# A change to a kernel

A Trainium2 kernel in raw Bass. Each change is traced through the code before it is run; then its result is given, and at the end why.

## The inputs

From the reference program:

~~~python
D_MODEL = 2048
BATCH = 1
SEQ = 256
DEPTH = 1
EPS = 1e-6
BLOCK = 128
NEG_INF = -1e30
MLA_HEADS = 8
MLA_NOPE = 128
MLA_ROPE = 64
MLA_V = 128
MLA_Q_RANK = 512
MLA_KV_RANK = 256
MLA_QK = MLA_NOPE + MLA_ROPE
ROPE_THETA = 10000.0
SWA_HEADS = 16
SWA_KV_HEADS = 2
SWA_HD = 64
SWA_GROUP = SWA_HEADS // SWA_KV_HEADS
WINDOW = 128
N_BUCKETS = 32
MAX_DISTANCE = 128
PEER_HEADS = 8
PEER_NKEYS = 128
PEER_N = PEER_NKEYS * PEER_NKEYS
PEER_DQ = 256
PEER_TOPK = 16
PEER_CHUNK = 64
MLA_OUT = MLA_HEADS * MLA_V
SWA_OUT = SWA_HEADS * SWA_HD
MIX_WIDTH = MLA_OUT + SWA_OUT
IN_SPLITS = (MLA_Q_RANK, MLA_KV_RANK, MLA_ROPE, SWA_HEADS * SWA_HD, SWA_KV_HEADS * SWA_HD, SWA_KV_HEADS * SWA_HD)
IN_COLS = sum(IN_SPLITS)
GRID_W = 64
DA_HEADS = 4
DA_HEAD_DIM = 128
DA_WIDTH = DA_HEADS * 2 * DA_HEAD_DIM
Q_BLOCK = 128
NA_HEADS = 8
NA_HEAD_DIM = 128
NA_WIDTH = NA_HEADS * NA_HEAD_DIM
NA_KH_MAX = 8
NA_KW = 16
D_FF = 4 * D_MODEL
N_BRANCHES = 2
IN_COLS_2 = sum(IN_SPLITS_2)
def setup_inputs(seed=0):
    out = dict(first_inputs(seed))
    for name, value in second_inputs(seed + 1).items():
        if name != "x":
            out[name + "_2"] = value
    return out
def setup_inputs(seed=0):
    import zlib
    import numpy as np
    out = dict(_drawn_inputs(seed))
    spreads = {}
    factors = {'swa_sinks': 2.759, 'lam_k1_2': 64.0, 'na_rpb_2': 4.796, 'lam_k2_2': 3.724}
    for name, (base, spread) in spreads.items():
        noise = np.random.default_rng([zlib.crc32(name.encode()), seed]).standard_normal(out[name].shape)
        drawn = base * np.exp(spread * noise) if base else spread * noise
        out[name] = __import__('jax').numpy.asarray(drawn.astype(out[name].dtype))
    for name, factor in factors.items():
        out[name] = (out[name] * factor).astype(out[name].dtype)
    return out
~~~

## The kernel

This version passes the check below. Parts that the changes do not touch are left out, as marked.

~~~python
import numpy as np
NPIECE = 1024
def threshold_rows():
    import math
    thr = [float(b) for b in range(17)]
    for j in range(1, 16):
        thr.append(float(math.ceil(16.0 * 8.0 ** (j / 16.0) - 1e-9)))
    thr[0] = -3.0e38
    return np.array(thr, np.float32)
def constants():
    p = np.arange(128)
    c = np.zeros((128, 882), np.float32)
# ... lines 13 to 30 left out
def build(nc, D, out):
    import math
    import concourse.bass as bass
    from concourse import mybir
    from contextlib import ExitStack
# ... lines 36 to 42 stand in the diff
            return ctx.enter_context(nc.sbuf_tensor(name, shape, dt))
        sems = {}
        def sem(name):
            if name not in sems:
                sems[name] = ctx.enter_context(nc.semaphore(name))
            return sems[name]
# ... lines 49 to 51 left out
        AA = sb("AA", [128, 16, 2, 256], f32r)
        AH, AL = AA[:, :, 0, :], AA[:, :, 1, :]
        BB = sb("BB", [128, 16, 2, 256], f32r)
        BH, BL = BB[:, :, 0, :], BB[:, :, 1, :]
        R = sb("R", [128, 2, 2048])
        Y = sb("Y", [128, 2, 2048])
# ... lines 58 to 60 left out
        C = sb("C", [128, 882])
        GC = sb("GC", [128, 92])
# ... lines 63 to 66 left out
        PS = ctx.enter_context(nc.psum_tensor("PS", [128, 8, 512], f32))
        banks = [PS[:, i, :] for i in range(8)]
        ident, causal, upper, token = C[:, 0:128], C[:, 128:256], C[:, 256:384], C[:, 384:386]
# ... lines 70 to 75 left out
        def bf(ap):
            return ap.bitcast(f32)
        def row2(a, n, src):
            return src[:, a:a + n].rearrange("p (t n) -> p t n", t=2)
        def hl(buf, k0=0):
# ... lines 81 to 138 left out
        order = []
# ... lines 140 to 176 left out
        def walk(steps):
            count, latest, passed = {}, {}, {}
            def go(step, *a):
                if step in steps:
                    steps[step](*a)
            def up(engine, name):
                count[name] = count.get(name, 0) + 1
                latest[engine] = (sem(name), count[name])
                return latest[engine]
# ... lines 186 to 196 left out
            def fresh(engine, *toks):
                need = {}
                for s, v in flat(toks):
                    if v > max(passed.get((engine, s.name), 0), need.get(s.name, (s, 0))[1]):
                        need[s.name] = (s, v)
                for name, (s, v) in need.items():
                    passed[engine, name] = v
                return list(need.values())
            def everyone():
                return list(latest.values())
# ... lines 207 to 211 left out
                return ST[:, a:a + n]
            class Slots:
                def __init__(self, items, toks=()):
                    self.free = [(i, list(toks)) for i in items]
# ... lines 216 to 221 stand in the diff
                        tasks.remove(g)
                for _ in range(n_idle):
                    if idle and next(idle[0], 1) == 1:
                        idle.pop(0)
            def take(slots):
                while not slots.free:
                    step()
                return slots.free.pop(0)
            def wait_for(slots):
                while not slots.free:
                    yield
                return slots.free.pop(0)
# ... lines 234 to 240 left out
            def pipelined(units, depth, at_once=1, every=1, newest=False):
                active, n = [], 0
                units = list(units)
# ... lines 244 to 252 left out
            misc = Slots([4, 5, 6, 7])
# ... lines 254 to 268 left out
            def split_held():
                while low_held:
                    go("split_lo", low_held.pop(0))
                    up("DVE", "lo_split")
            def ensure_split(i, hold=False):
                while n_split[0] <= min(i, len(order) - 1):
                    n = n_split[0]
                    while n_load[0] <= min(n + NR - 1, len(order) - 1):
                        go("load_piece", n_load[0])
                        n_load[0] += 1
                    go("split_hi", n)
                    up("ACT", "hi_split")
                    low_held.append(n)
                    if not hold:
                        split_held()
                    n_split[0] += 1
# ... lines 285 to 290 left out
            def used_up(hold=False):
                last = up("PE", "piece_used")
                if at[0] < len(order):
                    ensure_split(at[0] + NH - 2, hold)
                return last
            def gemm(name, first, kts, lh, ll, ltok, step_idle=1, hold=0, mid=False, lead=LEAD, low_late=False):
                pair, free = take(accs)
                b = [banks[2 * pair], banks[2 * pair + 1]]
                n = kts // 2
                for c in range(n):
                    while len(ltok) < (min(c + lead, n) if c >= hold else c + 1):
                        step(0)
                    i, low = piece(name, first + c, hold=low_late)
                    high = fresh("PE", (s_hi, i + 1))
                    if mid:
                        go("mm", i, b, c, n, lh, ll, high, low, fresh("PE", ltok[c], free), (0,))
                        step(step_idle)
                        split_held()
                        go("mm", i, b, c, n, lh, ll, [], [], [], (1,))
                    else:
                        go("mm", i, b, c, n, lh, ll, high, low, fresh("PE", ltok[c], free))
                    last = used_up(low_late and not mid)
                    if c < n - 1:
# ... lines 314 to 320 stand in the diff
                for c in range(n - 3):
                    while len(ltok) < min(c + LEAD, n):
                        step(0)
                    i, low = piece(name, first + c)
                    go("mm", i, b, c, n, lh, ll, fresh("PE", (s_hi, i + 1)), low, fresh("PE", ltok[c], free))
                    used_up()
                    step()
                while len(ltok) < n:
                    step(0)
                held = [(piece(name, first + c, n - 1 - c), c) for c in range(n - 3, n)]
                for t in range(2):
                    go("mm_rows", [(i, c, split if t == 0 else []) for (i, split), c in held], t, b, n, lh, ll,
                       fresh("PE", ltok, free))
                    if t == 0:
                        last = up("PE", "rows_done")
# ... lines 336 to 342 stand in the diff
            def gemm_wide(name, units, both, toks, post, lead=2):
                taken = [take(accs) for _ in units]
                for c in range(4):
                    while len(toks) < min(2 * c + lead, 8):
                        step(0)
                    for n, (u, (pair, free)) in enumerate(zip(units, taken)):
# ... lines 349 to 355 stand in the diff
                        elif n < len(units):
                            step()
            def transposed(srcs, bank, *toks):
                go("transpose", srcs, bank, fresh("PE", toks))
                return up("PE", "transposed")
            def trans_split(src, kts, hi, lo, gcol, toks, free, done, pause=True):
                for k0 in range(0, kts, 2):
                    bank, bfree = yield from wait_for(misc)
                    tk = transposed([src(k0 + i, t) for i in range(2) for t in range(2)], bank, toks, bfree)
                    if pause:
                        yield
                    g = None if gcol is None else [gcol(k0), gcol(k0 + 1)]
                    wa = fresh("ACT", tk, free)
                    th = up("ACT", "x_hi")
                    wv = fresh("DVE", th, free)
                    go("x_split", bank, hi(k0, 2), lo(k0, 2), g, wa, wv)
                    low = up("DVE", "x_lo")
                    misc.give(bank, low)
                    done.append(low)
# ... lines 375 to 379 left out
            def norm_part(ssp, F, toks):
                s, part = stat(2), stat(2)
                go("norm_part", ssp, s, part, F, fresh("DVE", toks))
                return part, up("DVE", "norm_part")
            def norm_row(ss, F, r, part, toks):
                go("norm_row", ss, F, r, part, fresh("DVE", toks))
                return up("DVE", "row_root")
            def late_stat(ssp, F, toks, delay):
                ss, r, box = stat(2), stat(2), []
                def later():
# ... lines 390 to 395 left out
            def late_squares(src, junk, F, toks, delay):
                ss, r, box = stat(2), stat(2), []
                def later():
# ... lines 399 to 432 left out
            def rope(x, U, H, c, s, toks, room=None):
                go("rope", x, U, H, c, s, TMP if room is None else room, fresh("DVE", toks, latest["DVE"]))
                return up("DVE", "roped")
            def evac2(pair, b, last, dst, *toks, r=None):
# ... lines 437 to 442 left out
            def attend(scores, U, nk, scale, sink, pslots, blocks, pv, finish, combine=None, per_head=None, added=None, slack=0):
                bank, bfree = yield from wait_for(misc)
                tk = scores(bank, bfree)
# ... lines 446 to 475 left out
                bank, bfree = yield from wait_for(misc)
                tk = transposed([ps[:, 128 * n:128 * n + 128] for n in range(blocks)], bank, te, bfree)
# ... lines 478 to 489 left out
                bank, bfree = yield from wait_for(misc)
                tk = pv(bank, PTb[:, pt, :], [tc, bfree])
# ... lines 492 to 533 left out
            nA = []
# ... lines 535 to 547 left out
            def bias_gen():
                t2, tk, t_sel = {}, {}, {}
# ... lines 550 to 578 left out
                for n in range(8):
                    looked[n], bfree = yield from wait_for(misc)
# ... lines 581 to 614 left out
            def k_side(te=te):
# ... lines 616 to 625 left out
                for k in range(2):
                    bank, bfree = yield from wait_for(misc)
                    tk = transposed([pad[:, t, k, d] for d in range(2) for t in range(2)], bank, tn, bfree)
# ... lines 629 to 638 left out
            def kpe_side(bank=bank, last=last):
# ... lines 640 to 644 left out
                bank, bfree = yield from wait_for(misc)
                go("kpe_turn", half, bank, fresh("PE", tc, bfree))
                tk = up("PE", "kpe_turned")
# ... lines 648 to 656 left out
            def q_side(ts, te, j):
# ... lines 658 to 661 left out
                for k0 in (0, 2):
                    bank, bfree = yield from wait_for(misc)
                    tk = transposed([ts[:, t, 128 * (k0 + i):128 * (k0 + i) + 128] for i in range(2) for t in range(2)],
# ... lines 665 to 679 left out
            def swa_unit(t, h0):
                U = 2 if t else 4
# ... lines 682 to 832 left out
            def mla_unit(t, h0):
                U = 2 if t else 4
# ... lines 835 to 932 left out
            def sub_scores(c):
                i, split = piece("sub_keys", c)
                for q4 in range(2):
                    for t in range(2):
# ... lines 937 to 940 left out
                        tk = used_up() if end else up("PE", "sub_scores")
# ... lines 942 to 1015 left out
            def q_post(u, pair, last):
                qi, qfree = take(q_slots)
                go("q_low", qi, pair, fresh("ACT", last, qfree))
                tl = up("ACT", "q_low")
# ... lines 1020 to 1023 left out
                th = up("ACT", "q_hi")
# ... lines 1025 to 1033 left out
            def row_of_r2(start=everything):
# ... lines 1035 to 1038 left out
                bank, bfree = yield from wait_for(misc)
                tk = transposed([half[:, 128 * t:128 * t + 128] for t in range(2)], bank, a, bfree)
# ... lines 1041 to 1049 left out
            def u_post(u, pair, last):
                ti, tfree = take(sum_slots)
                go("gelu_low", ti, pair, fresh("ACT", last, tfree, t_row))
                tl = up("ACT", "gelu_low")
# ... lines 1054 to 1056 left out
                def later():
# ... lines 1058 to 1074 left out
            def prepare(sc):
                free = vdone.get(sc - 2)
                done = wB[sc] = []
                gated, high = {}, {}
# ... lines 1079 to 1106 left out
            nA, r_ready = [], []
            for sc in range(16):
# ... lines 1109 to 1113 left out
                for j in range(4):
# ... lines 1115 to 1117 left out
                    if sc == 15:
                        t_R = t_R + out_r
# ... lines 1120 to 1125 left out
            everything = everyone()
# ... lines 1127 to 1146 left out
            def qk_post(pair, b, last, name, dst, j, turn, mul):
                ts, free = take(rows)
                te = evac2(pair, b, last, lambda t: ts[:, t, :], free, t_r3, r=r3)
                def later():
# ... lines 1151 to 1160 left out
                    for k0 in (0, 2):
                        bank, bfree = yield from wait_for(misc)
                        tk = transposed([ts[:, t, 128 * (k0 + i):128 * (k0 + i) + 128] for i in range(2) for t in range(2)],
# ... lines 1164 to 1190 left out
            def na_unit(h):
# ... lines 1192 to 1204 left out
                def masked_first():
# ... lines 1206 to 1208 left out
                    yield from attend(scores, 2, 256, 1.0, None, pslots, 4, pv, finish,
                                      added=(lambda u: nbs[h % 2][:, 256 * u:256 * u + 256].rearrange("p (s k) -> p s k", s=2),
# ... lines 1211 to 1267 left out
            nC = []
# ... lines 1269 to 1284 left out
            branch_read = last
            everything = everyone()
            go("load_post", "post_mix", fresh("POOL", everything))
            t_gw = landing("post_landed")
            n_sq = [0]
            t_sq = []
            def square(x, acc, toks, scale=1.0):
                wa = fresh("ACT", toks, latest["ACT"])
                go("junk_square", junks[n_sq[0] % 4], x, acc, scale, wa)
                n_sq[0] += 1
                return up("ACT", "junk_square")
            def weigh(j, ty, t_gw, ssy):
                c = slice(512 * j, 512 * j + 512)
                for t in range(2):
                    a = square(Y[:, t, c], ssy[:, t, j:j + 1], [ty, everything, t_r4], r4[:, t:t + 1])
                    t_sq.append(a)
                    go("scaled_gain", Y[:, t, c], Y[:, t, c], c, r4[:, t:t + 1], fresh("DVE", a, t_gw))
# ... lines 1302 to 1308 stand in the diff
                        wa = fresh("ACT", tk, branch_read)
                        th = up("ACT", "x_hi")
                        wv = fresh("DVE", th, branch_read)
# ... lines 1312 to 1318 stand in the diff
                        a.append(up("DVE", "post_add"))
                    ready.append(a)
                    turned.append([])
                    for k0 in (4 * j, 4 * j + 2):
                        bank, bfree = yield from wait_for(misc)
# ... lines 1324 to 1333 stand in the diff
                while len(turned) < 8:
                    yield
                for j in range(4):
                    for t in range(2):
                        t_R.append(square(R[:, t, 512 * j:512 * j + 512], ssr[:, t, j:j + 1], ready[j]))
                    yield
                go("norm_stat", ssr, ss4, 2048, r4, fresh("DVE", t_R))
# ... lines 1341 to 1344 left out
            ssy = stat(8).rearrange("p (t c) -> p t c", t=2)
            t_gain, row_ends, r_mix = [], [], stat(2)
            def weighed_rows(j):
                c = slice(512 * j, 512 * j + 512)
# ... lines 1349 to 1359 stand in the diff
                    for t in range(2):
# ... lines 1361 to 1369 stand in the diff
            up_free = everything
            t_R = []
            go("load_post", "post_mlp", fresh("POOL", everything))
            t_gw = landing("post_landed")
            z_slots = Slots(range(4), everything)
            wB, vdone = {s: [] for s in range(8)}, {}
            ss4, r4, t_r4 = stat(2), stat(2), []
            tasks.append(mlp_squares(r_ready, nA))
            def up_post(u, pair, last):
                zi, zfree = take(z_slots)
                go("up_low", zi, pair, fresh("ACT", last, zfree))
                tl = up("ACT", "up_low")
                go("up_sum", zi, pair, fresh("DVE", tl))
# ... lines 1383 to 1385 left out
                def later():
# ... lines 1387 to 1392 left out
                    th = up("ACT", "square_hi")
# ... lines 1394 to 1427 left out
            for s in range(9):
# ... lines 1429 to 1435 left out
                for j in range(4):
                    if d == 7 and j == 3:
                        part, t_part = norm_part(ssy[:, :, 0:3], 2048, t_sq[-6:])
# ... lines 1439 to 1454 left out
        def tensor_program(e):
            def mm(outp, l, r, start, stop):
                return e.matmul(outp, l, r, start=start, stop=stop)
            def consts(wpe, wact=(), wdve=()):
                for mark in wpe:
                    e.wait_ge(*mark)
            def gemm_piece(i, b, c, n, lh, ll, high, low, free, kks=(0, 1)):
# ... lines 1462 to 1477 left out
                for kk in kks:
                    kt = 2 * c + kk
                    w = slice(512 * kk, 512 * kk + 512)
                    for t in range(2):
                        a = slice(128 * t, 128 * t + 128)
                        last = mm(b[t][:, :], lh[:, kt, a], wlo[:, s, w], False, kt == 2 * n - 1)
                if kks[-1] == 1:
                    last.then_inc(s_used, 1)
            def gemm_rows(held, t, b, n, lh, ll, free):
                for mark in free:
                    e.wait_ge(*mark)
                a = slice(128 * t, 128 * t + 128)
                for i, c, split in held:
                    s = i % NH
                    for mark in split:
                        e.wait_ge(*mark)
                    for kk in range(2):
                        kt = 2 * c + kk
                        w = slice(512 * kk, 512 * kk + 512)
                        mm(b[t][:, :], lh[:, kt, a], whi[:, s, w], False, False)
                        high = mm(b[t][:, :], ll[:, kt, a], whi[:, s, w], False, False)
                        last = mm(b[t][:, :], lh[:, kt, a], wlo[:, s, w], False, kt == 2 * n - 1)
                    if t == 1:
                        high.then_inc(s_hi_used, 1)
# ... lines 1502 to 1514 stand in the diff
                        w = slice(256 * kk + 128 * m, 256 * kk + 128 * m + 128)
                        last = mm(b[m][:, :], whi[:, s, w], x, kt == 0, False)
                last.then_inc(s_hi_used, 1)
                for mark in low:
                    e.wait_ge(*mark)
                for kk in range(4):
                    kt = 4 * c + kk
                    for m in range(2):
# ... lines 1523 to 1528 stand in the diff
                for n, s in enumerate(srcs):
                    last = e.transpose(banks[bank][:, 128 * n:128 * n + 128], s, ident)
                last.then_inc(sem("transposed"), 1)
            def bias_mm(bank, slot, parts, ready):
                for mark in ready:
                    e.wait_ge(*mark)
                for k in range(8):
                    for i, part in enumerate(parts):
                        last = mm(banks[bank][:, 64 * k:64 * k + 64], OH[slot][:, k, :], part, i == 0, i == 2)
                last.then_inc(sem("bias_looked_up"), 1)
            def kpe_mm(i, bank, split, free):
# ... lines 1540 to 1544 left out
                o = banks[bank][0:64, 0:256]
                for kt in range(16):
                    w = slice(64 * kt, 64 * kt + 64)
                    mm(o, whi[:, s, w], AH[:, kt, :], kt == 0, False)
                    high = mm(o, whi[:, s, w], AL[:, kt, :], False, False)
                    last = mm(o, wlo[:, s, w], AH[:, kt, :], False, kt == 15)
                high.then_inc(s_hi_used, 1)
# ... lines 1552 to 1601 left out
            def sub_scores(i, c, q4, t, bank, end, split, ready):
# ... lines 1603 to 1607 left out
                for m in range(4):
# ... lines 1609 to 1613 left out
                    high = mm(o, AL[:, hp, a], whi[:, s, w], False, False)
                    last = mm(o, AH[:, hp, a], wlo[:, s, w], False, True)
                if end:
                    high.then_inc(s_hi_used, 1)
                last.then_inc(s_used if end else sem("sub_scores"), 1)
            def da_scores(bank, h, t, ready):
                for mark in ready:
                    e.wait_ge(*mark)
                for c in range(2):
                    last = mm(banks[bank][:, 256 * c:256 * c + 256], QA[:, 2 * h + c, 128 * t:128 * t + 128],
                              KA[:, 2 * h + c, :], True, True)
                last.then_inc(sem("scores"), 1)
            def da_pv(bank, pt, h, ready):
                for mark in ready:
                    e.wait_ge(*mark)
                for kb in range(2):
                    last = mm(banks[bank][:, 0:256], pt[:, 128 * kb:128 * kb + 128],
                              VA[:, kb, 256 * h:256 * h + 256], kb == 0, kb == 1)
                last.then_inc(sem("weighed"), 1)
            def na_scores(bank, h, ready):
                for mark in ready:
                    e.wait_ge(*mark)
                for t in range(2):
                    last = mm(banks[bank][:, 256 * t:256 * t + 256], QN[:, h, 128 * t:128 * t + 128], KN[:, h, :], True, True)
                last.then_inc(sem("scores"), 1)
            def na_pv(bank, pt, h, ready):
                for mark in ready:
                    e.wait_ge(*mark)
                for t in range(2):
                    for kb in range(2):
                        last = mm(banks[bank][:, 128 * t:128 * t + 128],
# ... lines 1645 to 1651 stand in the diff
        def scalar_program(e):
            def act(o, x, func, name, **kw):
                e.activation(o, x, func, **kw).then_inc(sem(name), 1)
            def consts(wpe, wact, wdve):
                for mark in wact:
                    e.wait_ge(*mark)
            def prime(s):
                e.wait_ge(sem("prime"), 1)
                e.activation(s[:, 1:2], s[:, 0:1], ACT.Copy)
            def split_hi(n):
# ... lines 1662 to 1665 left out
                e.activation(whi[:, n % NH, :], raw[:, n % NR, :], ACT.Copy).then_inc(s_hi, 1)
            def x_square(j, ssx, landed, _):
                c = slice(512 * j, 512 * j + 512)
                for mark in landed:
                    e.wait_ge(*mark)
                act(Y[:, 0, c], R[:, 0, c], ACT.Square, "x_square_a", accum_out=ssx[:, 0, j:j + 1])
            def x_split(bank, hi, lo, g, ready, _):
                for mark in ready:
                    e.wait_ge(*mark)
                b = banks[bank][:, :].rearrange("p (k n) -> p k n", k=2)
                if g is None:
                    act(hi, b, ACT.Copy, "x_hi")
                else:
                    e.activation(hi[:, 0:1, :], b[:, 0:1, :], ACT.Copy, scale=g[0])
                    act(hi[:, 1:2, :], b[:, 1:2, :], ACT.Copy, "x_hi", scale=g[1])
            def row_squares(s0, s1, j0, j1, ss, F, r, ready, _, __):
# ... lines 1682 to 1684 left out
            def group_squares(x, t, ss, ready):
                for mark in ready:
                    e.wait_ge(*mark)
                act(TMP[:, :], x[:, t, :], ACT.Square, "group_square", accum_out=ss[:, t:t + 1])
            def head_square(tmp, x, ready):
# ... lines 1690 to 1695 stand in the diff
                act(d0, b[0][:, :], ACT.Copy, "out_a", scale=1.0 if r is None else r[:, 0:1])
            def row_exp(s, U, nk, ps, nm, sm, scale, per_head, ready):
                for mark in ready:
                    e.wait_ge(*mark)
                for u in range(U):
                    last = e.activation(ps[:, u * nk:(u + 1) * nk], s[:, u * nk:(u + 1) * nk], ACT.Exp,
                                        bias=nm[:, u:u + 1], scale=scale if per_head is None else per_head[:, u:u + 1],
                                        accum_out=sm[:, u:u + 1])
                last.then_inc(sem("row_exp"), 1)
# ... lines 1705 to 1708 left out
            def copy_pt(pt, bank, blocks, ready):
                for mark in ready:
                    e.wait_ge(*mark)
                act(PTb[:, pt, 0:128 * blocks], banks[bank][:, 0:128 * blocks], ACT.Copy, "pt_a")
# ... lines 1713 to 1754 left out
            def sub_out(c, q4, t, bank, r, ready):
# ... lines 1756 to 1758 left out
                act(SC[:, t, h0:h0 + 4, :], banks[bank][:, :].rearrange("p (h n) -> p h n", h=4), ACT.Copy, "sub_out",
                    scale=r[:, t:t + 1])
# ... lines 1761 to 1787 left out
            def cols(dst, bank, mul, ready):
                for mark in ready:
                    e.wait_ge(*mark)
                act(dst, banks[bank][:, :].rearrange("p (k n) -> p k n", k=2), ACT.Copy, "cols", scale=mul)
            def da_out(bank, h, t, ready):
                for mark in ready:
                    e.wait_ge(*mark)
                act(QA[:, 2 * h:2 * h + 2, 128 * t:128 * t + 128],
                    banks[bank][:, 0:256].rearrange("p (c n) -> p c n", c=2), ACT.Copy, "da_out")
            def gate_sigmoid(j, b, r, ready):
                for mark in ready:
                    e.wait_ge(*mark)
                e.activation(gate[j][:, 0, :], b[0][:, :], ACT.Sigmoid, scale=r[:, 0:1])
                act(gate[j][:, 1, :], b[1][:, :], ACT.Sigmoid, "gate_sigmoid", scale=r[:, 1:2])
            def junk_square(junk, x, acc, scale, ready):
                for mark in ready:
                    e.wait_ge(*mark)
                act(junk, x, ACT.Square, "junk_square", scale=scale, accum_out=acc)
            def up_low(zi, pair, ready):
                for mark in ready:
                    e.wait_ge(*mark)
                act(zs[zi].rearrange("p (m n) -> p m n", m=2), PS[:, 2 * pair:2 * pair + 2, 256:512], ACT.Copy, "up_low")
            def square_hi(zi, k, ready):
                for mark in ready:
# ... lines 1812 to 1818 stand in the diff
                  "gelu": gelu, "r2_row": r2_row, "gelu_low": gelu_low,
                  "expert_hi": expert_hi, "lam_exp": lam_exp, "cols": cols, "da_out": da_out,
                  "gate_sigmoid": gate_sigmoid,
                  "junk_square": junk_square, "up_low": up_low, "square_hi": square_hi})
        def vector_program(e):
            at, turn = [0], [0]
# ... lines 1825 to 1827 left out
            def root(ss, n, F, y, mul=1.0, plus=None):
                w = RT[:, turn[0] % 2, 0:2 * n].rearrange("p (a n) -> p a n", a=2)
                turn[0] += 1
                x, a = [w[:, i, :] for i in range(2)]
                first = mul * 9.0 / 64.0
# ... lines 1833 to 1837 left out
                then(e.tensor_scalar(y.bitcast(i32), x.bitcast(i32), -0.5,
                                     1597463007.0 - 1.0e5 + math.log2(first) * 2.0 ** 23, ALU.mult, ALU.add))
# ... lines 1840 to 1851 left out
            def consts(wpe, wact, wdve):
                for mark in wdve:
                    e.wait_ge(*mark)
            def split_lo(n):
# ... lines 1856 to 1858 left out
                e.tensor_tensor(wlo[:, n % NH, :], raw[:, n % NR, :], bf(whi[:, n % NH, :]), ALU.subtract).then_inc(s_lo, 1)
# ... lines 1860 to 1871 left out
            def norm_part(ssp, s, part, F, ready):
# ... lines 1873 to 1876 left out
                e.tensor_scalar(part, s, 1.0 / F, 1e-6, ALU.mult, ALU.add).then_inc(sem("norm_part"), 1)
            def norm_row(ss, F, r, part, ready):
                for mark in ready:
                    e.wait_ge(*mark)
                root(ss, 1, F, r, 1.0, part).then_inc(sem("row_root"), 1)
# ... lines 1882 to 1890 left out
            def x_split(bank, hi, lo, g, _, ready):
# ... lines 1892 to 1894 left out
                if g is None:
                    e.tensor_tensor(lo, b, bf(hi), ALU.subtract).then_inc(sem("x_lo"), 1)
                else:
# ... lines 1898 to 1900 left out
                    last.then_inc(sem("x_lo"), 1)
            def head_sum(tmp, U, ss, ready):
# ... lines 1903 to 1905 left out
            def head_root(ss, U, L, mul, r, ready):
                for mark in ready:
                    e.wait_ge(*mark)
                root(ss, 2 * U, L, r, mul).then_inc(sem("head_root"), 1)
            def head_scale(x, U, L, r, ready):
# ... lines 1911 to 1914 left out
            def rope(x, U, H, c, s, room, ready):
# ... lines 1916 to 1922 left out
                for i in range(2):
                    e.tensor_tensor(a[:, :, i, :], x[:, :, i, :], cb, ALU.mult)
                    last = e.tensor_tensor(b[:, :, i, :], x[:, :, 1 - i, :], sn, ALU.mult)
                then(last)
# ... lines 1927 to 1932 stand in the diff
                if r is None:
                    e.tensor_copy(d1, b[1][:, :]).then_inc(sem("out_v"), 1)
                else:
                    e.tensor_scalar(d1, b[1][:, :], r[:, 1:2], None, ALU.mult).then_inc(sem("out_v"), 1)
            def row_max(bank, U, nk, m, nm, sink, scale, per_head, ready):
                for mark in ready:
                    e.wait_ge(*mark)
                then(e.tensor_reduce(m, banks[bank][:, 0:U * nk].rearrange("p (u k) -> p u k", u=U), AX.X, ALU.max))
# ... lines 1941 to 1944 left out
                if per_head is None:
                    last = e.tensor_scalar(nm, m, -scale, None, ALU.mult)
# ... lines 1947 to 1949 left out
            def biased_max(bank, U, nk, added, ps, m, nm, sink, ready):
# ... lines 1951 to 1962 left out
            def sink_gap(es, sink, m, ready):
                for mark in ready:
                    e.wait_ge(*mark)
                e.tensor_tensor(es, sink, m, ALU.subtract).then_inc(sem("sink_gap"), 1)
# ... lines 1967 to 1973 left out
            def copy_pt(pt, bank, blocks, ready):
                for mark in ready:
                    e.wait_ge(*mark)
                e.tensor_copy(PTb[:, pt, 0:128 * blocks], banks[bank][:, 0:128 * blocks]).then_inc(sem("pt_v"), 1)
# ... lines 1978 to 2016 left out
            def angles(pf, ready):
# ... lines 2018 to 2031 left out
                for bits in (8, 19, 30, None):
                    if bits is None:
                        part = rest
                    else:
                        part = math.floor(rest * 2.0 ** (bits - 3)) / 2.0 ** (bits - 3)
# ... lines 2037 to 2121 left out
            def q_lo(u, qi, ready):
# ... lines 2123 to 2125 left out
                e.tensor_tensor(AL[:, k, :], qsum[qi].rearrange("p (m n) -> p m n", m=2), bf(AH[:, k, :]),
                                ALU.subtract).then_inc(sem("q_lo"), 1)
# ... lines 2128 to 2150 left out
            def gate_gap(hs, ready):
                for mark in ready:
                    e.wait_ge(*mark)
                e.tensor_tensor(idg[2].rearrange("p (h k) -> p h k", h=8)[:, hs], W2[:, hs],
                                W2[:, hs, 0:1].to_broadcast([128, 4, 16]), ALU.subtract).then_inc(sem("gate_gap"), 1)
# ... lines 2156 to 2228 left out
            def expert_lo(sc, k0, ready):
# ... lines 2230 to 2232 left out
                e.tensor_tensor(AL[:, o:o + 2, :], glt[sc % 2][:, 256 * k0:256 * k0 + 512].rearrange("p (k n) -> p k n", k=2),
                                bf(AH[:, o:o + 2, :]), ALU.subtract).then_inc(sem("expert_lo"), 1)
# ... lines 2235 to 2249 left out
            def da_combine(ps, ri, rl, lam, ready):
# ... lines 2251 to 2256 left out
                e.scalar_tensor_tensor(out=ps[:, 0:256], in0=ps[:, 0:256], scalar=ri[:, 0:1], in1=ps[:, 256:512],
                                       op0=ALU.mult, op1=ALU.subtract).then_inc(sem("da_combined"), 1)
# ... lines 2259 to 2304 left out
            def post_gain(o, x, c, ready):
                for mark in ready:
                    e.wait_ge(*mark)
                e.tensor_tensor(o, x, grow[:, c], ALU.mult).then_inc(sem("post_gain"), 1)
            def post_add(t, c, r, x, ready):
                for mark in ready:
                    e.wait_ge(*mark)
                e.scalar_tensor_tensor(out=R[:, t, c], in0=x[:, t, c], scalar=r[:, t:t + 1], in1=R[:, t, c], op0=ALU.mult,
                                       op1=ALU.add).then_inc(sem("post_add"), 1)
            def scaled_gain(o, x, c, r, ready):
                for mark in ready:
                    e.wait_ge(*mark)
                e.scalar_tensor_tensor(out=o, in0=x, scalar=r, in1=grow[:, c], op0=ALU.mult,
                                       op1=ALU.mult).then_inc(sem("post_gain"), 1)
# ... lines 2319 to 2332 left out
            def square_lo(zi, k, ready):
                for mark in ready:
                    e.wait_ge(*mark)
                e.tensor_tensor(BL[:, k:k + 2, :], zs[zi].rearrange("p (m n) -> p m n", m=2), bf(BH[:, k:k + 2, :]),
                                ALU.subtract).then_inc(sem("square_lo"), 1)
            def down_row(b, t, c, ready):
                for mark in ready:
                    e.wait_ge(*mark)
                e.tensor_tensor(Y[:, t, c], Y[:, t, c], b[t][:, :], ALU.add).then_inc(sem("down_add"), 1)
            def down_add(b, c, ready):
                for mark in ready:
                    e.wait_ge(*mark)
                for t in range(2):
# ... lines 2346 to 2352 stand in the diff
                  "k_scale": k_scale, "k_rows": k_rows, "spread_kpe": spread_kpe, "residual": residual,
                  "scaled_residual": scaled_residual, "group_root": group_root, "q_sum": q_sum, "q_lo": q_lo, "top16": top16, "i16_cast": i16_cast, "candidates": candidates,
                  "gate_gap": gate_gap, "gate_norm": gate_norm, "rank_halves": rank_halves, "rank_match": rank_match,
                  "rank_pick": rank_pick, "rank_sum": rank_sum, "expert_ids": expert_ids,
# ... lines 2357 to 2359 left out
                  "down_row": down_row, "post_gain": post_gain, "post_add": post_add, "relu_square": relu_square,
                  "scaled_gain": scaled_gain, "row_squared": row_squared, "up_sum": up_sum, "square_lo": square_lo,
                  "down_add": down_add})
        def gpsimd_program(e):
            def prime(s):
                e.memset(s, 1.0).then_inc(sem("prime"), 1)
            def load_inputs(BD):
                e.dma_start(GC[:, :], D["gain_cols"]).then_inc(sem("gain_cols_landed"), 16)
                e.dma_start(POS[:, :], D["pos"]).then_inc(sem("pos_landed"), 16)
                e.dma_start(C[:, 834:882], D["consts"][:, 834:882]).then_inc(sem("freq_landed"), 16)
# ... lines 2370 to 2375 left out
            def reload_x(ready):
                for mark in ready:
                    e.wait_ge(*mark)
                e.dma_start(R[:, :, :], x_v).then_inc(sem("x_again"), 16)
# ... lines 2380 to 2417 left out
        def sync_program(e):
            def load_inputs(_):
                e.dma_start(ident, D["consts"][:, 0:128]).then_inc(sem("ident_landed"), 16)
            def load_x(j):
                c = slice(512 * j, 512 * j + 512)
                e.dma_start(R[:, :, c], x_v[:, :, c]).then_inc(sem(f"x_landed{j}"), 16)
            def load_consts():
                e.dma_start(C[:, 128:834], D["consts"][:, 128:834]).then_inc(sem("consts_landed"), 16)
# ... lines 2426 to 2440 left out
            def store(j, t, ready):
# ... lines 2442 to 2444 left out
                e.dma_start(out_v[:, t, c], R[:, t, c]).then_inc(sem(f"out_stored{2 * j + t}"), 16)
# ... lines 2446 to 2453 left out
        def _(e):
            sync_program(nc.sync)
        @block.gpsimd
        def _(e):
            gpsimd_program(nc.gpsimd)
        @block.scalar
        def _(e):
            scalar_program(nc.scalar)
        @block.vector
        def _(e):
            vector_program(nc.vector)
        @block.tensor
        def _(e):
# ... lines 2467 to 2486 left out
    I = {k: np.asarray(v) for k, v in inputs.items()}
# ... lines 2488 to 2548 left out
~~~

## The check

Each version is built for the chip and then run in the instruction-level simulator with its race detector on. The run must end, and the outputs must be finite and agree with the reference within bounds. A version can fail by a data race, a semaphore race, a deadlock, NaN or inf, wrong values, a read of memory that it has not written, or a refusal by the build. The simulator fills memory that was never written with NaN and refuses most reads of bytes that still belong to an earlier tile. The race detector takes semaphore waits and drains, with what follows from them, as order. Queue order serves between TensorE's matmuls and transposes, except in the row-tile case below; on another engine it does not order a compute instruction's write after an earlier compute instruction's read, whatever the distance. It also counts as data races, when nothing orders them, two engines on one PSUM bank and 32-partition quadrant, reads included; two matmuls from different row tiles of one tiling mode into one bank and quadrant; and two Pool instructions in which different Q7 cores both read or both write the same 16 partitions, the cores being counted from each operand's start partition. A wait on an engine's compute instruction covers its earlier compute instructions. Most reads of SBUF or PSUM bytes last written under another tensor's name are refused, padding included.

## Change 1, to the kernel above

~~~diff
--- before.py
+++ after.py
@@ -36,7 +36,7 @@
     f32, f32r = mybir.dt.float32, mybir.dt.float32r
     i32, u32, b16 = mybir.dt.int32, mybir.dt.uint32, mybir.dt.bfloat16
     ALU, ACT, AX = mybir.AluOpType, mybir.ActivationFunctionType, mybir.AxisListType
-    LEAD, LEADT = 3, 4
+    LEAD, LEADT, WARM_JOINT = 3, 4, 7
     NR, NH, NST = 5, 3, 1112
     with ExitStack() as ctx:
         def sb(name, shape, dt=f32):
@@ -216,6 +216,10 @@
                 def give(self, item, *toks):
                     self.free.append((item, list(toks)))
             tasks, idle = [], []
+            def keep_warm(n):
+                bank, bfree = misc.free.pop(0)
+                go("warm", bank, n, fresh("PE", bfree))
+                misc.give(bank, up("PE", "warmed"))
             def step(n_idle=1):
                 for g in list(tasks):
                     if next(g, 1) == 1:
@@ -314,7 +318,7 @@
                         step(step_idle)
                     split_held()
                 return pair, b, last
-            def gemm_rows(name, first, kts, lh, ll, ltok, after):
+            def gemm_rows(name, first, kts, lh, ll, ltok, after, late_split=False):
                 pair, free = take(accs)
                 b = [banks[2 * pair], banks[2 * pair + 1]]
                 n = kts // 2
@@ -336,7 +340,7 @@
                     else:
                         for _ in held:
                             last = up("PE", "piece_used")
-                        if at[0] < len(order):
+                        if at[0] < len(order) and not late_split:
                             ensure_split(at[0])
                     after(t, b, last)
                 return pair, b, last
@@ -349,7 +353,8 @@
                         i, low = piece(name, 4 * u + c)
                         high = fresh("PE", (s_hi, i + 1))
                         b = [banks[2 * pair], banks[2 * pair + 1]]
-                        go("mm_wide", i, b, c, both, high, low, fresh("PE", toks[2 * c:2 * c + 2], free))
+                        go("mm_wide", i, b, c, both, high, low, fresh("PE", toks[2 * c], free),
+                           fresh("PE", toks[2 * c + 1]))
                         last = used_up()
                         if c == 3:
                             post(u, pair, last)
@@ -1302,7 +1307,7 @@
                     a = up("DVE", "post_gain")
                 return a
             def mix_residual(r, tr, toks, lastR, ready, done):
-                turned = []
+                turned = [None]
                 def split(j):
                     for k0, bank, tk in turned[j]:
                         g = [GC[:, 70 + k0 + i:71 + k0 + i] for i in range(2)]
@@ -1312,7 +1317,8 @@
                         go("x_split", bank, AH[:, k0:k0 + 2, :], AL[:, k0:k0 + 2, :], g, wa, wv)
                         done.append(up("DVE", "x_lo"))
                         misc.give(bank, done[-1])
-                for j in range(4):
+                ensure_split(at[0] + 1)
+                for j in range(1, 4):
                     a = []
                     for t in range(2):
                         go("post_add", t, slice(512 * j, 512 * j + 512), r, Y, fresh("DVE", tr, toks, lastR))
@@ -1324,10 +1330,7 @@
                         tk = transposed([R[:, t, 128 * (k0 + i):128 * (k0 + i) + 128] for i in range(2) for t in range(2)],
                                         bank, a, bfree)
                         turned[-1].append((k0, bank, tk))
-                    if j == 0:
-                        ensure_split(at[0] + 1)
-                    else:
-                        yield
+                    yield
                     split(j)
                     yield
             def mlp_squares(ready, turned):
@@ -1349,11 +1352,50 @@
                 def after(t, b, last):
                     go("post_gain", Y[:, t, c], b[t][:, :], c, fresh("DVE", last, t_gw, everything))
                     t_gain.append(up("DVE", "post_gain"))
-                    a = square(b[t][:, :], ssy[:, t, j:j + 1], [t_gain[-1], everything])
-                    t_sq.append(a)
-                    if j == 3:
-                        row_ends.append(norm_row(ssy[:, t, 3:4], 2048, r_mix[:, t:t + 1], part[:, t:t + 1], [a, t_part]))
+                    t_sq.append(square(b[t][:, :], ssy[:, t, j:j + 1], [t_gain[-1], everything]))
                 return after
+            def row_end(t, b, last):
+                t_sq.append(square(b[t][:, :], ssy[:, t, 3:4], [last, everything]))
+                row_ends.append(norm_row(ssy[:, t, 3:4], 2048, r_mix[:, t:t + 1], part[:, t:t + 1], [t_sq[-1], t_part]))
+            def row_gain(t, b, last):
+                c = slice(1536, 2048)
+                go("post_gain", Y[:, t, c], b[t][:, :], c, fresh("DVE", last, t_sq[-1], t_gw, everything))
+                t_gain.append(up("DVE", "post_gain"))
+            nA, r_ready, added = [], [], []
+            def first_add(t):
+                go("post_add", t, slice(0, 512), r_mix, Y, fresh("DVE", row_ends[t], t_gain, t_R))
+                added.append(up("DVE", "post_add"))
+            def turn(t):
+                bank, bfree = take(misc)
+                return bank, transposed([R[:, t, 128 * k:128 * k + 128] for k in range(4)], bank, added[t], bfree)
+            def high(t, k0, bank, tk):
+                go("half_hi", bank, t, k0, fresh("ACT", tk, branch_read))
+                return up("ACT", "x_hi")
+            def low(t, k0, bank, th):
+                go("half_lo", bank, t, k0, fresh("DVE", th, branch_read))
+                return up("DVE", "x_lo")
+            def first_turn(t, b, last):
+                if t == 0:
+                    row_end(t, b, last)
+                    first_add(0)
+                    row_gain(t, b, last)
+                    return
+                bank0, tk = turn(0)
+                row_end(t, b, last)
+                keep_warm(WARM_JOINT)
+                th = [high(0, k0, bank0, tk) for k0 in (0, 2)]
+                ensure_split(at[0], True)
+                first_add(1)
+                bank1, tk = turn(1)
+                for k0 in (0, 2):
+                    tl = low(0, k0, bank0, th[k0 // 2])
+                misc.give(bank0, tl)
+                for k0 in (0, 2):
+                    nA.append(low(1, k0, bank1, high(1, k0, bank1, tk)))
+                misc.give(bank1, nA[-1])
+                split_held()
+                row_gain(t, b, last)
+                r_ready.append(list(added))
             for j in range(4):
                 if j < 3:
                     pair, b, last = gemm("w_out_2", 8 * j, 16, BH, BL, nC)
@@ -1361,9 +1403,8 @@
                         weighed_rows(j)(t, b, last)
                 else:
                     part, t_part = norm_part(ssy[:, :, 0:3], 2048, t_sq)
-                    pair, b, last = gemm_rows("w_out_2", 8 * j, 16, BH, BL, nC, weighed_rows(j))
+                    pair, b, last = gemm_rows("w_out_2", 8 * j, 16, BH, BL, nC, first_turn, True)
                 accs.give(pair, t_gain[-2:], t_sq[-2:])
-            nA, r_ready = [], []
             everything = everyone()
             finish_tasks()
             tasks.append(mix_residual(r_mix, row_ends, t_gain, t_R, r_ready, nA))
@@ -1502,13 +1543,16 @@
                         last.then_inc(s_used, 1)
                 if t == 0:
                     last.then_inc(sem("rows_done"), 1)
-            def wide_piece(i, b, c, both, high, low, free):
+            def wide_piece(i, b, c, both, high, low, free, second):
                 s = i % NH
                 for mark in free:
                     e.wait_ge(*mark)
                 for mark in high:
                     e.wait_ge(*mark)
                 for kk in range(4):
+                    if kk == 2:
+                        for mark in second:
+                            e.wait_ge(*mark)
                     kt = 4 * c + kk
                     x = both[:, kt, :, :].rearrange("p a n -> p (a n)")
                     for m in range(2):
@@ -1523,6 +1567,12 @@
                         w = slice(256 * kk + 128 * m, 256 * kk + 128 * m + 128)
                         last = mm(b[m][:, 0:256], wlo[:, s, w], both[:, kt, 0, :], False, kt == 15)
                 last.then_inc(s_used, 1)
+            def warm(bank, n, ready):
+                for mark in ready:
+                    e.wait_ge(*mark)
+                for _ in range(n):
+                    last = mm(banks[bank][:, 0:256], ident, C[:, 0:256], True, True)
+                last.then_inc(sem("warmed"), 1)
             def transpose(srcs, bank, ready):
                 for mark in ready:
                     e.wait_ge(*mark)
@@ -1645,7 +1695,7 @@
                                   pt[:, 256 * t + 128 * kb:256 * t + 128 * kb + 128],
                                   VN[:, kb, 128 * h:128 * h + 128], kb == 0, kb == 1)
                 last.then_inc(sem("weighed"), 1)
-            walk({"consts": consts, "mm": gemm_piece, "mm_rows": gemm_rows, "mm_wide": wide_piece, "transpose": transpose, "bias_mm": bias_mm,
+            walk({"consts": consts, "warm": warm, "mm": gemm_piece, "mm_rows": gemm_rows, "mm_wide": wide_piece, "transpose": transpose, "bias_mm": bias_mm,
                   "kpe_mm": kpe_mm, "kpe_turn": kpe_turn, "swa_scores": swa_scores, "swa_pv": swa_pv,
                   "mla_scores": mla_scores, "mla_pv": mla_pv, "sub_scores": sub_scores,
                   "da_scores": da_scores, "da_pv": da_pv, "na_scores": na_scores, "na_pv": na_pv})
@@ -1690,6 +1740,13 @@
                 for mark in ready:
                     e.wait_ge(*mark)
                 act(tmp, x, ACT.Square, "head_square")
+            def half_hi(bank, t, k0, ready):
+                for mark in ready:
+                    e.wait_ge(*mark)
+                for k in (k0, k0 + 1):
+                    last = e.activation(AH[:, k, 128 * t:128 * t + 128], banks[bank][:, 128 * k:128 * k + 128], ACT.Copy,
+                                        scale=GC[:, 70 + k:71 + k])
+                last.then_inc(sem("x_hi"), 1)
             def evac2(b, d0, d1, r, ready, _):
                 for mark in ready:
                     e.wait_ge(*mark)
@@ -1812,7 +1869,7 @@
                     e.wait_ge(*mark)
                 act(BH[:, k:k + 2, :], zs[zi].rearrange("p (m n) -> p m n", m=2), ACT.Copy, "square_hi")
             walk({"prime": prime, "consts": consts, "split_hi": split_hi, "x_square": x_square, "x_split": x_split, "row_squares": row_squares,
-                  "group_squares": group_squares, "head_square": head_square, "evac2": evac2, "row_exp": row_exp,
+                  "group_squares": group_squares, "head_square": head_square, "half_hi": half_hi, "evac2": evac2, "row_exp": row_exp,
                   "sink_exp": sink_exp, "copy_pt_a": copy_pt, "rope_tables": rope_tables, "scaled_cols": scaled_cols,
                   "kpe_out": kpe_out, "kpe_in": kpe_in, "squares": squares,
                   "residual_square": residual_square, "q_low": q_low, "q_hi": q_hi, "sub_out": sub_out, "gate_exp": gate_exp,
@@ -1927,6 +1984,15 @@
                 e.wait_ge(s_vec, at[0])
                 e.tensor_tensor(x[:, :, 0, :], a[:, :, 0, :], b[:, :, 0, :], ALU.subtract)
                 e.tensor_tensor(x[:, :, 1, :], a[:, :, 1, :], b[:, :, 1, :], ALU.add).then_inc(sem("roped"), 1)
+            def half_lo(bank, t, k0, ready):
+                for mark in ready:
+                    e.wait_ge(*mark)
+                for k in (k0, k0 + 1):
+                    a = slice(128 * t, 128 * t + 128)
+                    last = e.scalar_tensor_tensor(out=AL[:, k, a], in0=banks[bank][:, 128 * k:128 * k + 128],
+                                                  scalar=GC[:, 70 + k:71 + k], in1=bf(AH[:, k, a]), op0=ALU.mult,
+                                                  op1=ALU.subtract)
+                last.then_inc(sem("x_lo"), 1)
             def evac2(b, d0, d1, r, _, ready):
                 for mark in ready:
                     e.wait_ge(*mark)
@@ -2346,7 +2412,7 @@
                     last = e.tensor_tensor(Y[:, t, c], Y[:, t, c], b[t][:, :], ALU.add)
                 last.then_inc(sem("down_add"), 1)
             walk({"consts": consts, "split_lo": split_lo, "x_square": x_square, "norm_stat": norm_stat, "norm_part": norm_part, "norm_row": norm_row, "row_squares": row_squares,
-                  "x_split": x_split, "head_sum": head_sum, "head_root": head_root, "head_scale": head_scale, "rope": rope, "evac2": evac2,
+                  "x_split": x_split, "head_sum": head_sum, "head_root": head_root, "head_scale": head_scale, "rope": rope, "half_lo": half_lo, "evac2": evac2,
                   "row_max": row_max, "biased_max": biased_max, "sink_gap": sink_gap, "row_inv": row_inv, "copy_pt_v": copy_pt, "above": above, "above_sel": above_sel, "table_steps": table_steps, "mask_parts": mask_parts,
                   "bias_mask": bias_mask, "angles": angles, "pad_k": pad_k, "swa_out": swa_out,
                   "mla_out": mla_out, "gain_rows": gain_rows, "gain_row": gain_row, "q_scale": q_scale,
~~~

### Trace

1. The hunks, in order.
- `WARM_JOINT = 7`, a constant.
- `keep_warm`: pops a `misc` bank, step `warm`, semaphore `warmed`.
- `gemm_rows` gains `late_split`, which skips `ensure_split(at[0])` after t=1.
- `gemm_wide` passes `toks[2*c]` and `toks[2*c+1]` as separate wait lists.
- `mix_residual`: `turned = [None]`, j from 1, `ensure_split(at[0] + 1)` at its head.
- `weighed_rows` loses its j==3 branch; `row_end`, `row_gain`, `first_add`, `turn`, `high`, `low`, `first_turn` are new. They touch, among others, R, Y, AH, AL, r_mix, `misc` banks, and semaphores `x_hi`, `x_lo`, `post_add`, `transposed`.
- The j=3 call takes `first_turn, True`; the later `nA, r_ready` reset goes.
- `wide_piece` waits on `second` at kk==2.
- `warm` (TensorE), `half_hi` (ScalarE) and `half_lo` (VectorE) are defined and registered.

2. `keep_warm`. `misc = Slots([4, 5, 6, 7])`; `turn(0)` has popped one bank, so three remain unless background tasks hold them; the tasks' own lines are partly left out. `warm` multiplies `ident` by `C[:, 0:256]`, both fp32, N=256, 1 KiB of a bank, `start` and `stop` true. C columns 0:128 land with `ident_landed` and 128:256 with `consts_landed`, long before this phase; the TensorE wait is in lines left out. The count is one `up("PE", "warmed")` per one `then_inc`. It matches.

3. `late_split`. The next weight split moves into `first_turn`: `ensure_split(at[0], True)` issues `split_hi` on ScalarE, and `split_held()` issues `split_lo` after the `half_lo` calls. Could this cycle? `split_hi` needs a piece already loaded and its slot released by `s_lo`, from an earlier `split_lo`, and by `s_hi_used`, which the t==1 rows increment, already queued ahead on TensorE. VectorE reaches `split_lo` after `half_lo`, which needs ScalarE's `half_hi`, which needs transposes fed by `post_add`. No edge runs back from this `split_lo`. It does not deadlock.

4. `gemm_wide`. Trip c=0: kk 0,1 read kt 0,1 and wait on `toks[0]`; kk 2,3 read kt 2,3 and wait on `toks[1]`. Trip c=3: `toks[6]`, `toks[7]`, kt 12..15. `while len(toks) < min(2 * c + lead, 8)` with lead 2 guarantees index 2c+1. For `nA`, `first_turn` appends two tokens (k0 = 0, 2) and `mix_residual` six (j = 1..3), making eight in kt order. The second unit finds its tokens already in `passed`, and its matmuls follow on the same queue. This holds.

5. `mix_residual` indices. `turned[0]` is None and `split` is called with j = 1..3 only. `r_ready[0]` is `list(added)`, two `post_add` tokens, so `mlp_squares` finds `ready[0..3]`. `everything = everyone()` comes after the loop, and `latest["DVE"]` is then `row_gain(1)`, so the `grow` reload by `load_post` waits for the last `grow` reader.

6. Accumulator banks at j=3. For t=0, ScalarE's `square(b[0])` waits on `rows_done`; VectorE's `row_gain(0)` waits on `t_sq[-1]`, that same square. TensorE meanwhile writes b[1], another bank. For t=1, `row_gain(1)` waits on square 1. `accs.give(pair, t_gain[-2:], t_sq[-2:])` carries both readers of each bank. No two engines meet there.

7. `first_add`. t=0 waits on `row_ends[0]`, six `t_gain` tokens and `t_R`; it reads Y[:, 0, 0:512] and `r_mix[:, 0:1]`. t=1 waits on `row_ends[1]`, which follows the norm of column 1. `row_ends[0]` rests on a square that waited on `rows_done`, so earlier TensorE reads of R are covered. This closes.

8. The new misc banks. `turn(t)` puts four 128-column transposes, k = 0..3, into one bank: 512 fp32, exactly 2 KiB, all 128 partitions. `half_hi` and `half_lo` each take half of that bank (columns 0:256 for k0=0, 256:512 for k0=2). Are ScalarE and VectorE kept apart on the bank, whole?

9. Bank1 by hand. The loop is `for k0 in (0, 2): nA.append(low(1, k0, bank1, high(1, k0, bank1, tk)))`.
- k0=0: ScalarE `half_hi` waits on `fresh("ACT", tk, branch_read)`, reads columns 0:256 and increments `x_hi` to, say, v. VectorE `half_lo` waits on `x_hi >= v` and reads columns 0:256 of bank1.
- k0=2: ScalarE `half_hi` gets `fresh("ACT", tk, branch_read)` again. Both marks are in `passed["ACT", ...]`, so the list is empty. It reads columns 256:512 of bank1 straight after the first `half_hi`, and increments to v+1.
- The k0=0 `half_lo` waits only for v, not v+1, and the k0=2 `half_hi` never waits on `x_lo`.
Thus `half_lo(1, 0)` and `half_hi(1, 2)` are unordered, both reading bank1 in all four quadrants.

10. Bank0. `th = [high(0, k0, bank0, tk) for k0 in (0, 2)]` gives values v-2 and v-1. `low(0, 0, ...)` waits on `th[0]` only. VectorE's intervening wait, `row_ends[1]`, rests on square 1, which ScalarE ran before either `half_hi`. So `half_lo(0, 0)` and `half_hi(0, 2)` are unordered on bank0 as well. The post_add of t=1 may delay VectorE, but supplies no semaphore from `half_hi(0, 2)`.

11. Does reading disjoint columns excuse it? The Trainium skill's PSUM page states that two engines on one bank and 32-partition quadrant collide, reads against reads included and disjoint columns included, and that guarding goes by bank × quadrant. By contrast, `x_split` issues both ScalarE halves of a bank before the single `x_hi` on which VectorE waits, so it has no such overlap.

12. Remaining places. `half_hi` writes AH after `tk`, which follows the t==1 rows on TensorE, and after `branch_read`; AL likewise. Consumers wait on `low(1, k0)`, which covers `low(0, k0)` on the same engine. `GC[:, 70 + k]`, k 0..3, is the column set that `split` used for j = 0 before the change. Values are intact: AH = g·x rounded, AL = g·x − AH. Operands are legal: PSUM is read by ScalarE and VectorE only, one PSUM tensor input each.

13. Weighing. Nothing found points to a refusal, deadlock, wrong token count or unwritten read. The bank1 overlap follows from the wait lists on every schedule: the ordering between `half_lo(1, 0)` and `half_hi(1, 2)` is absent, and bank0 shows the same gap. The forecast is a data race of the PSUM bank kind, first met on the misc banks in `first_turn`.

Verdict before the run: it fails with a data race (chance of passing: 5 in 100).

### Result

The version failed with a data race.

~~~text
PsumBankConflict: PSUM bank conflict (core 0): DVE READ(PS) and the earlier Activation READ(PS) both use PSUM bank 6, partitions 0-31, and nothing orders them: the earlier instruction is Activation instruction #1454 and engine DVE is only synchronized with Activation instructions through #1452.
Prior Instruction I-8036 : ACT Activation out=[dt.float32r@AA_set+1536:[[8192, 128], [1, 128]]] in=[dt.float32@PS_set+3456:[[4096, 128], [1, 128]], 0, dt.float32@GC_set+73:[[92, 128], [1, 1]], 0] func=ActivationFunctionType.Copy  update:S[x_hi]++1
Current Instruction I-14662 : DVE TensorScalarPtr wait:S[x_hi]>=66 out=[dt.float32r@AA_set+256:[[8192, 128], [1, 128]]] in=[dt.float32@PS_set+3072:[[4096, 128], [1, 128]], dt.float32@GC_set+70:[[92, 128], [1, 1]], dt.float32@AA_set:[[8192, 128], [1, 128]]] op0=AluOpType.mult reverse0=False op1=AluOpType.subtract reverse1=False apply_transpose=False is_tensor_scalar_addr=False is_scalar_tensor_tensor=True is_tensor_tensor_scan=False negate_second_output=False 
~~~

## Trying a fix

Step 10 found it. The DVE read is `half_lo(0, 0)`: bank 6, column 0, AL block 0, `x_hi` >= 66. The Activation read is the second instruction of `half_hi(0, 2)`: offset 3456, column 384 of bank 6, GC column 73. Step 9 names the same slip on bank1; each low must follow both highs of its bank.

~~~diff
--- before.py
+++ after.py
@@ -1389,8 +1389,9 @@
                 bank1, tk = turn(1)
                 for k0 in (0, 2):
-                    tl = low(0, k0, bank0, th[k0 // 2])
+                    tl = low(0, k0, bank0, th[-1])
                 misc.give(bank0, tl)
+                th = [high(1, k0, bank1, tk) for k0 in (0, 2)]
                 for k0 in (0, 2):
-                    nA.append(low(1, k0, bank1, high(1, k0, bank1, tk)))
+                    nA.append(low(1, k0, bank1, th[-1]))
                 misc.give(bank1, nA[-1])
                 split_held()
~~~

On each bank the first `half_lo` now waits for the `x_hi` count of the second `half_hi`, and that covers the first. Neither `half_hi` waits on `x_lo`, and `split_hi` still stands between the two banks' highs, so no cycle arises. Counts and the two `nA` tokens are unchanged. What remains is a fault that the first one hid, in AH, AL or the left-out lines; the printed waits show none. Chance of passing: 88 in 100.

The patched version passed the check.

The run confirms that with both edits the check passes; no run tested the bank1 edit alone, and the patched version was not run on a chip. The patch cures the fault: both `half_lo` reads of a bank follow both `half_hi` reads. The try's "must" is stricter than the rule: a `half_hi` of columns 256:512 that waited on `x_lo` for the `half_lo` of columns 0:256 would also keep that pair apart. It gives up the overlap of `half_lo` on columns 0:256 with `half_hi` on columns 256:512 of one bank, and keeps every part of the change. The printed code shows no other place to mend.

## Why change 1 failed

The deciding rule is that two engines on one bank and 32-partition quadrant conflict, reads and disjoint columns included. It comes from the check's text and the Trainium skill's PSUM page. Before the change these blocks went through `x_split`, whose one `x_hi` follows both ScalarE halves. By the same page, an actual overlap on a chip raises `PSUM_COLLISION`, and colliding readers mostly get wrong data; whether this pair overlaps in time is not run.

The trace in hindsight. Steps 8 to 11 decided it, and they hold. Step 13 put the bank1 pair first although the message names bank0. The message stops at bank0, so the bank1 pair was never reported by a run, though the printed wait lists show it unordered. The patched version orders both.

Step 2 left the TensorE constants wait to lines left out. Step 3 rested partly on `split_hi` lines left out, and step 4 on the default `lead`, its call being left out. The run of the patched version, which keeps these parts, settles those doubts for the simulator.

To carry over. When a change splits the reading of one PSUM bank between ScalarE and VectorE into parts, check every pair of reads, one from each engine, that share the bank and a 32-partition quadrant, whatever their columns. A wait must order each such pair, in either direction.
